# A change to a kernel

A Trainium2 kernel in Tile for eight cores. Each change is traced through the code before it is run; then its result is given, and at the end why.

## The inputs

From the reference program:

~~~python
D_MODEL = 1024
BATCH = 1
SEQ = 512
DEPTH = 2
CHUNK = 64
N_MIXERS = 2
MLSTM_HEADS = 4
MLSTM_DK = 128
MLSTM_DV = 256
CONV_W = 4
POOL_WINDOWS = (2, 4, 8, 16)
POOL_GROUPS = 4
POOL_GW = D_MODEL // POOL_GROUPS
MEM_LEN = 256
XATTN_HEADS = 4
XATTN_HD = D_MODEL // XATTN_HEADS
D_FF = 4 * D_MODEL
N_A = (DEPTH + 1) // 2
N_B = DEPTH // 2
ALPHA = (2 * DEPTH) ** 0.25
BETA = (8 * DEPTH) ** -0.25
LN_EPS = 1e-5
kernel_name = "hybrid_mlstm_pool_memxattn_trunk"
_drawn_inputs = setup_float32
def setup_float32(seed: int = 0) -> dict:
    key = jax.random.key(0)
    ks = jax.random.split(key, 20)
    H = MLSTM_HEADS
    nqk, nv = 2 * H * MLSTM_DK, H * MLSTM_DV
    p_in = nqk + nv + D_MODEL + 2 * H
    nrm = jax.random.normal
    f_bias = jnp.linspace(3.0, 6.0, H, dtype=jnp.float32)
    gate_b = jnp.concatenate([0.1 * nrm(ks[3], (N_A, H)),
                              f_bias[None, :] + 0.1 * nrm(ks[4], (N_A, H))], axis=-1)
    return {
        "x": nrm(ks[0], (BATCH, SEQ, D_MODEL), jnp.float32),
        "mem": nrm(ks[1], (BATCH, MEM_LEN, D_MODEL), jnp.float32),
        "mlstm_w_in": nrm(ks[2], (N_A, D_MODEL, p_in), jnp.float32) * D_MODEL ** -0.5,
        "mlstm_gate_b": gate_b,
        "mlstm_conv_w": nrm(ks[5], (N_A, CONV_W, nqk), jnp.float32) * CONV_W ** -0.5,
        "mlstm_norm_g": 1.0 + 0.02 * nrm(ks[6], (N_A, nv), jnp.float32),
        "mlstm_w_out": nrm(ks[7], (N_A, nv, D_MODEL), jnp.float32) * (nv ** -0.5) * BETA,
        "pool_w": nrm(ks[8], (N_B, POOL_GROUPS, POOL_GW, POOL_GW), jnp.float32) * (POOL_GW ** -0.5) * BETA,
        "pool_scale": 1.0 + 0.02 * nrm(ks[9], (N_B, D_MODEL), jnp.float32),
        "mem_w_kv": nrm(ks[10], (D_MODEL, 2 * D_MODEL), jnp.float32) * D_MODEL ** -0.5,
        "xattn_wq": nrm(ks[11], (DEPTH, D_MODEL, D_MODEL), jnp.float32) * D_MODEL ** -0.5,
        "xattn_wo": nrm(ks[12], (DEPTH, D_MODEL, D_MODEL), jnp.float32) * (D_MODEL ** -0.5) * BETA,
        "mlp_w1": nrm(ks[13], (DEPTH, D_MODEL, D_FF), jnp.float32) * D_MODEL ** -0.5,
        "mlp_b1": 0.01 * nrm(ks[14], (DEPTH, D_FF), jnp.float32),
        "mlp_w2": nrm(ks[15], (DEPTH, D_FF, D_MODEL), jnp.float32) * (D_FF ** -0.5) * BETA,
        "mlp_b2": 0.01 * nrm(ks[16], (DEPTH, D_MODEL), jnp.float32),
        "ln_g": 1.0 + 0.02 * nrm(ks[17], (DEPTH, 3, D_MODEL), jnp.float32),
        "ln_b": 0.02 * nrm(ks[18], (DEPTH, 3, D_MODEL), jnp.float32),
    }
def setup_float32(seed=0):
    import zlib
    import numpy as np
    out = dict(_drawn_inputs(seed))
    spreads = {}
    factors = {'mlstm_norm_g': 26.603, 'pool_scale': 25.277, 'mlp_b1': 8.0, 'mlp_b2': 6.289}
    for name, (base, spread) in spreads.items():
        noise = np.random.default_rng([zlib.crc32(name.encode()), seed]).standard_normal(out[name].shape)
        drawn = base * np.exp(spread * noise) if base else spread * noise
        out[name] = __import__('jax').numpy.asarray(drawn.astype(out[name].dtype))
    for name, factor in factors.items():
        out[name] = (out[name] * factor).astype(out[name].dtype)
    return out
def setup_inputs():
    return {k: jnp.asarray(v).astype(jnp.bfloat16) for k, v in setup_float32(0).items()}
~~~

## The kernel

This version passes the check below.

~~~python
import numpy as np
import ml_dtypes
import concourse.bass as bass
from concourse import mybir
BF = mybir.dt.bfloat16
F32 = mybir.dt.float32
AF = mybir.ActivationFunctionType
OP = mybir.AluOpType
AX = mybir.AxisListType
GROUPS = [list(range(8))]
ALPHA = 4.0 ** 0.25
EPS = 1e-5
MESH = ("core_a", "core_b", "hbm")
def input_shard_spec():
    return {
        "mlp_w1": (None, None, MESH),
        "mlp_b1": (None, MESH),
        "mlp_w2": (None, MESH, None),
    }
def _tables():
    b = np.zeros((8, 80, 4, 64), np.float32)
    t = np.arange(64)
    for pid in range(8):
        for g in range(4):
            w = 2 ** (g + 1)
            cnt = np.minimum(64 * pid + t + 1, w).astype(np.float32)
            for s in range(80):
                d = s - 16
                inside = (d <= t) & (d > t - w) & (64 * pid + d >= 0)
                b[pid, s, g, :] = inside / cnt - (d == t)
    return b.reshape(8 * 80, 256).astype(ml_dtypes.bfloat16)
def kernel(tc, ins, outs):
    nc = tc.nc
    out = outs[0]
    V, S, T, P, Y = nc.vector, nc.scalar, nc.tensor, nc.gpsimd, nc.sync
    i = np.arange(128)
    tri_d = nc.inline_tensor(np.where(i[:, None] > i[None, :], 1e30, 0.0).astype(np.float32), name="c_tri")
    al_hi = np.float32(ALPHA).astype(ml_dtypes.bfloat16)
    al_lo = np.float32(ALPHA - np.float32(al_hi)).astype(ml_dtypes.bfloat16)
    eye = np.eye(128, dtype=np.float32)
    idal_d = nc.inline_tensor(np.concatenate([eye, eye * np.float32(al_hi), eye * np.float32(al_lo)], axis=1).astype(ml_dtypes.bfloat16), name="c_idal")
    band_d = nc.inline_tensor(_tables(), name="c_band")
    pid = Y.partition_id()
    head = pid // 2
    mhalf = pid % 2
    SYNC = mybir.DependencyInfo(mybir.DependencyClass.Sync, mybir.DependencyReason.DATA)
    ET = mybir.EngineType
    with tc.sbuf_pool(name="keep", bufs=1) as kp, tc.psum_pool(name="psum", bufs=8) as pp, tc.manual_schedule(engines={ET.PE, ET.Activation, ET.DVE, ET.Pool}):
        cnt = [0]
        def uniq(n):
            cnt[0] += 1
            return f"{n}_{cnt[0]}"
        def psum(shape, dt=F32):
            return pp.tile(shape, dt, name=uniq("ps"), tag="ps", bufs=7)
        def sb(shape, dt, n, tag=None):
            return kp.tile(shape, dt, name=uniq(n), tag=tag or n, bufs=1)
        chain = []
        def bulk(out, in_, depth=3):
            d = Y.dma_start(out=out, in_=in_)
            if len(chain) >= depth:
                tc.add_manual_dep(d.ins, chain[-depth].ins.name, SYNC, reason="bulk loads in turn")
            chain.append(d)
            return d
        S.preload_act_table_set("softplus")
        ident = sb([128, 128], BF, "ident")
        idal = sb([128, 2, 128], BF, "idal")
        tri = sb([128, 128], F32, "tri")
        ones_b = sb([128, 128], BF, "ones_b")
        ones_m = sb([128, 128], BF, "ones_m")
        one_r = sb([1, 128], BF, "one_r")
        one_f = sb([1, 1], F32, "one_f")
        lnb_c = sb([128, 1], F32, "lnb_c")
        eps_c = sb([128, 1], F32, "eps_c")
        wrm = sb([128, 512], BF, "wrm")
        vr = sb([128, 128], BF, "vr")
        gb = sb([128, 2], BF, "gb")
        zero = sb([128, 512], F32, "zero", "e_0")
        V.memset(wrm[:], 0.5)
        V.memset(vr[:], 0.0)
        V.memset(one_f[:], 1.0)
        V.memset(one_r[:], 1.0)
        V.memset(lnb_c[:], float(np.log(EPS / 2)))
        V.memset(ones_b[:], 1.0)
        V.memset(eps_c[:], EPS)
        V.memset(ones_m[:], 1.0 / 1024)
        P.memset(zero[:], 0.0)
        def warm(n, cols=512):
            pw_ = pp.tile([128, 512], F32, name=uniq("pwarm"), tag="pwarm", bufs=1)
            for _ in range(n):
                T.matmul(pw_[:, 0:cols], wrm[:, 0:128], wrm[:, 0:cols], start=True, stop=True)
        x_sb = sb([128, 4, 1024], BF, "x_sb")
        xf = ins["x"][0]
        Y.dma_start(out=ident[:], in_=idal_d[:, 0:128])
        S.dma_start(out=x_sb[:, 0, :], in_=xf[0:128, :])
        S.dma_start(out=x_sb[:, 1, :], in_=xf[128:256, :])
        S.dma_start(out=x_sb[:, 2:4, :], in_=xf[256:512, :].rearrange("(r p) f -> p r f", p=128))
        wv_ = ins["mlstm_w_in"][0].rearrange("(k p) n -> p k n", p=128)
        wg = sb([128, 8, 2], BF, "wg")
        cwb = sb([4, 2, 128], BF, "cwb")
        wk_s, wq_s, wv_s, wo_s = (sb([128, 8, 128], BF, n) for n in ("wk_s", "wq_s", "wv_s", "wo_s"))
        for g in range(2):
            Y.dma_start(out=wg[:, :, g:g + 1], in_=wv_[:, :, bass.ds(head + (3072 + 4 * g), 1)])
        Y.dma_start(out=cwb[:], in_=ins["mlstm_conv_w"][0].rearrange("j (a n) -> j a n", a=2)[:, :, bass.ds(head * 128, 128)])
        Y.dma_start(out=gb[:], in_=ins["mlstm_gate_b"].rearrange("o (g h) -> o g h", g=2)[:, :, bass.ds(head, 1)].partition_broadcast(128).rearrange("p o g h -> p (o g h)"))
        Y.dma_start(out=wk_s[:], in_=wv_[:, :, bass.ds(head * 128 + 512, 128)])
        Y.dma_start(out=wq_s[:], in_=wv_[:, :, bass.ds(head * 128, 128)])
        Y.dma_start(out=wv_s[:], in_=wv_[:, :, bass.ds(pid * 128 + 1024, 128)])
        Y.dma_start(out=idal[:].rearrange("p a b -> p (a b)"), in_=idal_d[:, 128:384])
        Y.dma_start(out=tri[:], in_=tri_d[:, :])
        lng, lnb = ins["ln_g"], ins["ln_b"]
        Y.dma_start(out=vr[0:48, :], in_=lng.rearrange("l j (c f) -> (l j c) f", f=128))
        Y.dma_start(out=vr[48:96, :], in_=lnb.rearrange("l j (c f) -> (l j c) f", f=128))
        Y.dma_start(out=vr[96:104, :], in_=ins["mlp_b1"].rearrange("l (c f) -> (l c) f", f=128))
        Y.dma_start(out=vr[104:105, :], in_=ins["mlstm_norm_g"][:, bass.ds(pid * 128, 128)])
        chain.append(Y.dma_start(out=wo_s[:], in_=wv_[:, :, bass.ds(pid * 128 + 2048, 128)]))
        mem_sb = sb([128, 1024], BF, "mem_sb")
        bulk(mem_sb[:], ins["mem"][0][bass.ds(mhalf * 128, 128), :])
        wkv = ins["mem_w_kv"].rearrange("(k p) n -> p k n", p=128)
        wkh, wvh = sb([128, 8, 256], BF, "wkh"), sb([128, 8, 256], BF, "wvh")
        wqh, woh = [], []
        def load_qo(l):
            wqh.append(sb([128, 8, 256], BF, f"wqh{l}", "wqh"))
            woh.append(sb([128, 2, 1024], BF, f"woh{l}", "woh"))
            bulk(wqh[l][:], ins["xattn_wq"][l].rearrange("(k p) n -> p k n", p=128)[:, :, bass.ds(head * 256, 256)])
            return lambda: bulk(woh[l][:], ins["xattn_wo"][l][bass.ds(head * 256, 256), :].rearrange("(k p) n -> p k n", p=128))
        wout = sb([128, 8, 1024], BF, "wout")
        wov = ins["mlstm_w_out"][0].rearrange("(k p) n -> p k n", p=128)
        bulk(wkh[:], wkv[:, :, bass.ds(head * 256, 256)])
        then = load_qo(0)
        for c in range(4):
            bulk(wout[:, 2 * c:2 * c + 2, :], wov[:, 2 * c:2 * c + 2, :])
        bulk(wvh[:], wkv[:, :, bass.ds(head * 256 + 1024, 256)])
        then()
        rowp = sb([1, 2, 1536], BF, "rowp")
        b2r, b1r = rowp[:, :, 0:1024], rowp[:, :, 1024:1536]
        w1, w2 = [], []
        def load_w1(l):
            w1.append(sb([128, 8, 512], BF, f"w1{l}", "w10" if l == 0 else "x_sb"))
            v1 = ins["mlp_w1"][l].rearrange("(k p) n -> p k n", p=128)
            for c in range(2):
                bulk(w1[l][:, 4 * c:4 * c + 4, :], v1[:, 4 * c:4 * c + 4, :])
        def load_w2(l):
            w2.append(sb([128, 4, 1024], BF, f"w2{l}", "w20" if l == 0 else "xT"))
            v2 = ins["mlp_w2"][l].rearrange("(k p) n -> p k n", p=128)
            for c in range(2):
                bulk(w2[l][:, 2 * c:2 * c + 2, :], v2[:, 2 * c:2 * c + 2, :])
        warm(12)
        xT = sb([128, 8, 512], BF, "xT")
        def x_tr(r):
            for hf in range(2):
                pt = psum([128, 4, 128], BF)
                for k in range(4):
                    T.transpose(pt[:, k, :], x_sb[:, r, (hf * 4 + k) * 128:(hf * 4 + k + 1) * 128], ident[:])
                if hf == 0:
                    V.tensor_copy(xT[:, 0:4, r * 128:(r + 1) * 128], pt[:])
                else:
                    S.copy(xT[:, 4:8, r * 128:(r + 1) * 128], pt[:])
        x_tr(0)
        WG = sb([128, 8, 2, 64], BF, "WG")
        V.tensor_copy(WG[:], wg[:].unsqueeze(3).to_broadcast([128, 8, 2, 64]))
        x_tr(1)
        x_tr(2)
        pcw = psum([128, 8], BF)
        for a_ in range(2):
            T.transpose(pcw[:, a_ * 4:a_ * 4 + 4], cwb[:, a_, :], ident[0:4, 0:4])
        cwT = sb([128, 8], F32, "cwT")
        V.tensor_scalar(cwT[:], pcw[:], 1.0, None, OP.mult)
        x_tr(3)
        diag = sb([128, 8, 128], BF, "diag")
        for j in (4, 5, 6, 7, 0, 1, 2, 3):
            P.tensor_scalar(diag[:, j, :], ident[:], cwT[:, j:j + 1], None, OP.mult)
        psg = psum([128, 512])
        for k in range(8):
            T.matmul(psg[:], WG[:, k, :, :].rearrange("p a b -> p (a b)"), xT[:, k, :], start=(k == 0), stop=(k == 7))
        gbf = sb([128, 2], F32, "gbf")
        V.tensor_copy(gbf[:], gb[:])
        ngf = sb([128, 1], F32, "ngf")
        V.tensor_scalar(ngf[:], gb[:, 1:2], -1.0, None, OP.mult)
        f1 = lambda n, tag=None: sb([128, 512], F32, n, tag)
        l1, F, a, M = f1("l1"), f1("F"), f1("a"), f1("M")
        S.activation(l1[0:64, :], psg[64:128, :], AF.Softplus, bias=ngf[64:128, :], scale=-1.0)
        S.preload_act_table_set("exp_and_others")
        pus = []
        for ws in (wk_s, wq_s):
            pu = psum([128, 512])
            for k in range(8):
                T.matmul(pu[:], ws[:, k, :], xT[:, k, :], start=(k == 0), stop=(k == 7))
            pus.append(pu)
        us = []
        for qi in range(2):
            u = sb([128, 515], BF, f"u{qi}")
            P.memset(u[:, 0:3], 0.0)
            S.copy(u[:, 3:515], pus[qi][:])
            us.append(u)
        V.tensor_tensor_scan(F[0:64, :], l1[0:64, :], zero[0:64, :], 0.0, OP.add, OP.add)
        V.scalar_tensor_tensor(a[0:64, :], psg[0:64, :], gbf[0:64, 0:1], F[0:64, :], OP.add, OP.add)
        V.tensor_tensor_scan(M[0:64, :], a[0:64, :], a[0:64, :], 0.0, OP.max, OP.max)
        V.tensor_copy(M[64:128, :], M[0:64, :])
        Md = sb([128, 4, 128], F32, "Md")
        V.tensor_tensor(out=Md[:], in0=M[:].rearrange("p (j f) -> p j f", j=4),
                        in1=tri[:].unsqueeze(1).to_broadcast([128, 4, 128]), op=OP.add)
        mm = f1("mm")
        P.tensor_tensor(out=mm[0:64, :], in0=F[0:64, :], in1=M[0:64, :], op=OP.subtract)
        P.tensor_copy(mm[64:128, :], mm[0:64, :])
        qkT = []
        off = [0, 512, 896, 1152]
        W = sb([128, 1280], F32, "W")
        asc = sb([128, 4], F32, "asc")
        def w_exp(j):
            S.activation(W[:, off[j]:off[j] + 128], Md[:, j, :], AF.Exp, scale=-1.0, bias=asc[:, j:j + 1])
            if j < 3:
                S.activation(W[:, off[j] + 128:off[j] + 512 - 128 * j], M[:, (j + 1) * 128:], AF.Exp, scale=-1.0, bias=asc[:, j:j + 1])
        pcs, es = [], []
        for qi, cj in enumerate((4, 0)):
            pc = psum([128, 512])
            for j in range(4):
                T.matmul(pc[:], diag[:, cj + j, :], us[qi][:, j:j + 512], start=(j == 0), stop=(j == 3))
            pcs.append(pc)
        psa = psum([128, 4])
        for j in range(4):
            T.matmul(psa[:, j:j + 1], a[0:1, j * 128:(j + 1) * 128], one_f[:], start=True, stop=True)
        V.tensor_copy(asc[:], psa[:])
        for qi in range(2):
            e = f1(f"e_{qi}")
            S.activation(e[:], pcs[qi][:], AF.Tanh, scale=0.5)
            o_ = sb([128, 512], BF, f"qk{qi}")
            V.scalar_tensor_tensor(o_[:], e[:], 1.0, pcs[qi][:], OP.add, OP.mult)
            qkT.append(o_)
        w_exp(0)
        pvv = psum([128, 4, 128])
        for t in range(4):
            for k in range(8):
                T.matmul(pvv[:, t, :], xT[:, k, t * 128:(t + 1) * 128], wv_s[:, k, :], start=(k == 0), stop=(k == 7))
        kT, qT_ = qkT
        v_sb = sb([128, 4, 128], BF, "v_sb")
        for j in range(1, 4):
            w_exp(j)
        sc = sb([128, 1280], BF, "sc")
        pSs = []
        for j in range(4):
            n = 512 - 128 * j
            pS = psum([128, 512])
            T.matmul(pS[:, 0:n], kT[:, j * 128:(j + 1) * 128], qT_[:, j * 128:], start=True, stop=True)
            pSs.append(pS)
        pso_ = psum([128, 512])
        for k in range(8):
            T.matmul(pso_[:], wo_s[:, k, :], xT[:, k, :], start=(k == 0), stop=(k == 7))
        for j in range(4):
            n = 512 - 128 * j
            V.scalar_tensor_tensor(sc[:, off[j]:off[j] + n], pSs[j][:, 0:n], 0.25 * 128 ** -0.5, W[:, off[j]:off[j] + n], OP.mult, OP.mult)
            if j == 0:
                S.copy(v_sb[:], pvv[:])
        eo = f1("eo", "l1")
        S.activation(eo[:], pso_[:], AF.Tanh, scale=0.5)
        em2 = f1("em2", "a")
        S.activation(em2[:], mm[:], AF.Exp, scale=2.0, bias=lnb_c[:])
        pv = psum([128, 128], BF)
        T.transpose(pv[:], vr[:], ident[:])
        vec = sb([128, 105], F32, "vec")
        V.tensor_copy(vec[:], pv[:, 0:105])
        gb2 = sb([128, 48, 2], BF, "gb2")
        V.tensor_scalar(gb2[:, :, 0], vec[:, 0:48], -1.0, None, OP.mult)
        V.tensor_copy(gb2[:, :, 1], vec[:, 48:96])
        hng = sb([128, 1], F32, "hng")
        V.tensor_scalar(hng[:], vec[:, 104:105], 0.5, None, OP.mult)
        sog = f1("sog", "e_0")
        V.tensor_scalar(sog[:], eo[:], 1.0, hng[:], OP.add, OP.mult)
        pnum, pden = psum([128, 512]), psum([128, 512])
        for j in range(4):
            n = 512 - 128 * j
            T.matmul(pnum[:, j * 128:], v_sb[:, j, :], sc[:, off[j]:off[j] + n], start=(j == 0), stop=(j == 3))
        for j in range(4):
            n = 512 - 128 * j
            T.matmul(pden[:, j * 128:], ones_b[:], sc[:, off[j]:off[j] + n], start=(j == 0), stop=(j == 3))
        hsq = sb([128, 512], BF, "hsq")
        S.activation(hsq[:], pnum[:], AF.Square)
        ysend = sb([128, 8, 128], BF, "ysend")
        V.tensor_tensor(out=ysend[:, :, 0:64], in0=pnum[:].rearrange("p (s f) -> p s f", s=8), in1=sog[:].rearrange("p (s f) -> p s f", s=8), op=OP.mult)
        da = f1("da", "e_1")
        S.activation(da[:], pden[:], AF.Square, scale=float(np.sqrt(EPS / 2)))
        V.tensor_tensor(out=da[:], in0=da[:], in1=em2[:], op=OP.max)
        pssq = psum([128, 512])
        T.matmul(pssq[:], ones_b[:], hsq[:], start=True, stop=True)
        ysent = V.scalar_tensor_tensor(ysend[:, :, 64:128], pssq[:].rearrange("p (s f) -> p s f", s=8), 1.0 / 256, da[:].rearrange("p (s f) -> p s f", s=8), OP.mult, OP.add)
        S.preload_act_table_set("natural_log_exp_and_others")
        x0 = sb([128, 8, 64], BF, "x0")
        Y.dma_start(out=x0[:], in_=xT[:, :, bass.ds(pid * 64, 64)])
        chain.extend([ysent] * 3)
        load_w1(0)
        yr = sb([128, 8, 128], BF, "yr")
        memT = sb([128, 8, 128], BF, "memT")
        KT, VT = sb([128, 2, 128], BF, "KT"), sb([128, 2, 128], BF, "VT")
        ev_eng, last_evac = [0], [None]
        def evac(dst, src, scale=None):
            ev_eng[0] ^= 1
            if ev_eng[0]:
                if scale is None:
                    d = V.tensor_copy(dst, src)
                else:
                    d = V.tensor_scalar(dst, src, scale, None, OP.mult)
            elif scale is None:
                d = S.copy(dst, src)
            else:
                d = S.activation(dst, src, AF.Copy, scale=scale)
            last_evac[0] = d
        def mem_t():
            for hf in range(2):
                pt = psum([128, 4, 128], BF)
                for k in range(4):
                    T.transpose(pt[:, k, :], mem_sb[:, (hf * 4 + k) * 128:(hf * 4 + k + 1) * 128], ident[:])
                evac(memT[:, hf * 4:hf * 4 + 4, :], pt[:])
        def mem_kv(dst, w):
            pk = psum([128, 2, 128])
            for dt in range(2):
                for k in range(8):
                    T.matmul(pk[:, dt, :], w[:, k, dt * 128:(dt + 1) * 128], memT[:, k, :], start=(k == 0), stop=(k == 7))
            evac(dst[:], pk[:])
        wqT = [None, None]
        def q_tr(l):
            wqT[l] = sb([128, 2, 1152], BF, f"wqT{l}", "wqT")
            P.memset(wqT[l][:, :, 1024:1152], 0.0)
            for dt in range(2):
                for hf in range(2):
                    pt = psum([128, 4, 128], BF)
                    for k in range(4):
                        T.transpose(pt[:, k, :], wqh[l][:, hf * 4 + k, dt * 128:(dt + 1) * 128], ident[:])
                    evac(wqT[l][:, dt, hf * 512:(hf + 1) * 512], pt[:].rearrange("p a b -> p (a b)"))
            pb = psum([128, 2, 2])
            for dt in range(2):
                for k in range(8):
                    T.matmul(pb[:, dt, :], wqh[l][:, k, dt * 128:(dt + 1) * 128], gb2[:, l * 24 + k, :], start=(k == 0), stop=(k == 7))
            V.tensor_copy(wqT[l][:, :, 1024:1152].rearrange("p d (c e) -> p d c e", c=2)[:, :, :, 0], pb[:])
        def g_mm(l, cc, sems):
            Gm = sb([128, 9, 128], BF, f"Gm{l}", "Gm")
            for lo, hi in ((0, 4), (4, 8), (8, 9)):
                pg = psum([128, hi - lo, 128])
                for k in range(lo, hi):
                    for dt in range(2):
                        T.matmul(pg[:, k - lo, :], wqT[l][:, dt, k * 128:(k + 1) * 128], KT[:, dt, :], start=(dt == 0), stop=(dt == 1))
                evac(Gm[:, lo:hi, :], pg[:], 1.0 / 16)
                if lo == 0:
                    send_gh(cc, sems[0], Gs[l][0], Gm[:, 0:4, :].rearrange("p a b -> p (a b)"))
            send_gh(cc, sems[1], Gs[l][1], Gm[:, 4:9, :].rearrange("p a b -> p (a b)"))
        def h_mm(l):
            Hm = sb([128, 1024], BF, f"Hm{l}", "Hm")
            for n in range(2):
                ph = psum([128, 512])
                for dt in range(2):
                    T.matmul(ph[:], VT[:, dt, :], woh[l][:, dt, n * 512:(n + 1) * 512], start=(dt == 0), stop=(dt == 1))
                evac(Hm[:, n * 512:(n + 1) * 512], ph[:])
            return Hm
        def send_gh(cc, sem, dst, mine):
            inc = cc.remote_dma_broadcast_einops(dst[:], mine, remote_sem=sem, repeat="R p f -> S p R f")
            cc.wait_inc(sem, inc, acquire=[dst[:]])
        Gs, Hs = [], []
        def gh_tiles(l):
            Gs.append([sb([128, 8, 512], BF, f"Ga{l}", "Ga"), sb([128, 8, 640], BF, f"Gb{l}", "Gb")])
            Hs.append(sb([128, 8, 1024], BF, f"H{l}", "H"))
        gh_tiles(0)
        with tc.collective(replica_groups=GROUPS, shared_outs=[yr[:], Gs[0][0][:], Gs[0][1][:], Hs[0][:]], sems=4) as cc:
            inc = cc.remote_dma_broadcast_einops(yr[:], ysend[:], remote_sem=cc.sems[0], rearrange="R P S F -> S P R F")
            cc.wait_inc(cc.sems[0], inc, acquire=[yr[:]])
            q_tr(0)
            mem_t()
            mem_kv(KT, wkh)
            g_mm(0, cc, cc.sems[1:3])
            mem_kv(VT, wvh)
            yrv = yr[:].rearrange("p (h b) f -> p h b f", h=4)
            sq = sb([128, 4, 64], F32, "sq_y")
            V.tensor_tensor(out=sq[:], in0=yrv[:, :, 0, 64:128], in1=yrv[:, :, 1, 64:128], op=OP.add)
            V.tensor_scalar(sq[:], sq[:], 2.0 ** -60, 2.0 ** 60, OP.max, OP.min)
            S.activation(sq[:], sq[:], AF.Ln)
            S.activation(sq[:], sq[:], AF.Exp, scale=-0.5)
            yn = sb([128, 8, 64], BF, "yn")
            for b in range(2):
                V.tensor_tensor(out=yn[:].rearrange("p (h b) f -> p h b f", h=4)[:, :, b, :], in0=yrv[:, :, b, 0:64], in1=sq[:], op=OP.mult)
            Hm = h_mm(0)
            send_gh(cc, cc.sems[3], Hs[0], Hm[:])
            chain.extend([last_evac[0]] * 3)
        class Rows:
            def __init__(self, nr=64, parts=((0, 4), (4, 6), (6, 8))):
                self.nr, self.parts = nr, parts
                self.t = [psum([128, hi - lo, nr]) for lo, hi in parts]
            def at(self, lo, hi=None):
                for (a_, b_), t_ in zip(self.parts, self.t):
                    if a_ <= lo < b_:
                        return t_[:, lo - a_:(hi or lo + 1) - a_, :], (hi or lo + 1) == b_
        def add_alpha(r, X, bias=None, start=True, parts=None):
            for (lo, hi), t_ in zip(r.parts, r.t):
                if parts and (lo, hi) not in parts:
                    continue
                if bias is not None:
                    for c in range(lo, hi):
                        T.matmul(t_[:, c - lo, :], bias[:, c * 128:(c + 1) * 128], one_r[:, 0:r.nr], start=(start and c == lo), stop=False)
                for i_ in range(2):
                    T.matmul(t_[:], idal[:, i_, :], X[:, lo:hi, :], start=(start and i_ == 0 and bias is None), stop=(not start and i_ == 1))
        def colmm(r, w, xs, X, K=8):
            for c in range(8):
                dst, last = r.at(c)
                first = any(c == lo for lo, hi in r.parts)
                for k in range(K):
                    T.matmul(dst[:, 0, :], w(k, c), xs(k), start=(first and k == 0), stop=False)
                if last:
                    add_alpha(r, X, start=False, parts=[p_ for p_ in r.parts if p_[1] == c + 1])
        class Norm:
            def __init__(self, r, idx, scaled, halves=0):
                self.halves = halves
                self.r, self.nr, self.idx, self.scaled = r, r.nr, idx, scaled
                nr = r.nr
                self.rs = sb([128, 8, 2, 80], BF, "ln_rs")[:, :, :, 0:nr]
                self.rb = self.rs[:, :, 0, :]
                self.rg = sb([128, 8, 64], BF, "ln_rg", f"ln_rg{idx % 2}") if scaled else None
                if halves != 2:
                    self.st = psum([128, 2, nr])
            def gv(self, b_, lo, hi, nr):
                return vec[:, b_ + self.idx * 8 + lo:b_ + self.idx * 8 + hi].unsqueeze(2).to_broadcast([128, hi - lo, nr])
            def take(self, lo, hi):
                src = self.r.at(lo, hi)[0]
                if self.scaled:
                    V.tensor_tensor(out=self.rg[:, lo:hi, :], in0=src, in1=self.gv(0, lo, hi, 64), op=OP.mult)
                    S.activation(self.rs[:, lo:hi, 1, :], src, AF.Square)
                    S.copy(self.rb[:, lo:hi, :], src)
                else:
                    V.tensor_copy(self.rb[:, lo:hi, :], src)
                    S.activation(self.rs[:, lo:hi, 1, :], src, AF.Square)
                def late():
                    if self.halves:
                        self.row_sums(lo, hi, self.halves)
                    if self.halves != 2:
                        for c in range(lo, hi):
                            T.matmul(self.st[:], ones_m[:], self.rs[:, c, :, :], start=(c == 0), stop=(c == 7))
                return late
            def stats(self):
                nr, st = self.nr, self.st
                v = sb([128, 80], F32, "ln_v")[:, 0:nr]
                dup = lambda t: t.unsqueeze(1).to_broadcast([128, 2, nr])
                self.mean = sb([128, 160], F32, "ln_mean")[:, 0:2 * nr].rearrange("p (a b) -> p a b", a=2)
                self.rstd = sb([128, 160], F32, "ln_rstd")[:, 0:2 * nr].rearrange("p (a b) -> p a b", a=2)
                S.activation(v, st[:, 0, :], AF.Square)
                V.tensor_copy(self.mean, dup(st[:, 0, :]))
                V.tensor_tensor(out=v, in0=st[:, 1, :], in1=v, op=OP.subtract)
                V.tensor_scalar(v, v, 0.0, EPS, OP.max, OP.add)
                S.activation(v, v, AF.Ln)
                if self.scaled:
                    self.sd = sb([128, 2, 64], BF, "ln_sd")
                    S.activation(self.sd[64:128, 0, :], v[64:128, :], AF.Exp, scale=0.5)
                    V.tensor_copy(self.sd[0:64, 0, :], self.mean[0:64, 0, :])
                S.activation(self.rstd, dup(v), AF.Exp, scale=-0.5)
            def rr(self):
                return S.activation(self.sd[:, 1, :], self.rstd[:, 0, :], AF.Square)
            def whole(self, X, E=None, lo=0, hi=8):
                E = E or P
                nr = self.nr
                t = sb([128, 8, 80], F32, "ln_t" if E is P else "ln_tv")[:, lo:hi, 0:nr]
                bc = lambda u: u[:, 0, :].unsqueeze(1).to_broadcast([128, hi - lo, nr])
                E.tensor_tensor(out=t, in0=self.rb[:, lo:hi, :], in1=bc(self.mean), op=OP.subtract)
                E.tensor_tensor(out=t, in0=t, in1=bc(self.rstd), op=OP.mult)
                E.tensor_tensor(out=t, in0=t, in1=self.gv(0, lo, hi, nr), op=OP.mult)
                E.tensor_tensor(out=X[:, lo:hi, :], in0=t, in1=self.gv(48, lo, hi, nr), op=OP.add)
            def on_rows(self):
                pm = psum([128, 1])
                T.matmul(pm[:], self.rstd[0:1, :, :].rearrange("p a b -> p (a b)"), one_f[:], start=True, stop=True)
                sr = sb([128, 2], F32, "ln_sr")
                V.tensor_copy(sr[:, 1:2], pm[:])
                return sr
            def row_sums(self, lo, hi, halves):
                if lo == 0:
                    self.pm = psum([128, 2])
                for h in range(halves):
                    for c in range(lo, hi):
                        for j in range(2):
                            T.matmul(self.pm[h * 64:h * 64 + self.nr, j:j + 1], self.rs[:, c, j, :], ones_m[:, 0:1], start=(c == 0 and j == 0), stop=(c == 7 and j == 1))
            def row_stats(self, n, also=None):
                pm, sr = self.pm, sb([128, 3], F32, "ln_sr")
                v = sb([128, 1], F32, "ln_vr")
                V.tensor_copy(sr[0:n, 0:1], pm[0:n, 0:1])
                V.scalar_tensor_tensor(v[0:n, :], sr[0:n, 0:1], sr[0:n, 0:1], pm[0:n, 1:2], OP.mult, OP.subtract)
                if also:
                    also()
                V.tensor_scalar(v[0:n, :], v[0:n, :], -1.0, 0.0, OP.mult, OP.max)
                S.activation(v[0:n, :], v[0:n, :], AF.Ln, bias=eps_c[0:n, :])
                S.activation(sr[0:n, 1:2], v[0:n, :], AF.Exp, scale=-0.5)
                return sr
            def take_all(self, between=None):
                late = None
                for lo, hi in self.r.parts:
                    late = self.take(lo, hi)
                    if between:
                        between(lo, hi, late)
                    else:
                        late()
        def attention(l, r0, idx, hl=None, wn=4):
            G, H = Gs[l], Hs[l]
            nm = Norm(r0, idx, True)
            pS = psum([128, 2, 256])
            def scores(lo, hi):
                for k in range(lo, hi):
                    for hp in range(2):
                        T.matmul(pS[hp * 64:(hp + 1) * 64, :, :].rearrange("p a b -> p (a b)"), nm.rg[:, k, :] if k < 8 else nm.sd[:, 0, :],
                                 G[k // 4 if k < 8 else 1][:, hp * 4:hp * 4 + 4, (k % 4 if k < 8 else 4) * 128:(k % 4 if k < 8 else 4) * 128 + 128], start=(k == 0), stop=(k == 8))
            wait = []
            def part(lo, hi, late):
                if lo == 0:
                    scores(lo, hi)
                else:
                    wait.append((lo, hi))
                late()
            warm(wn)
            nm.take_all(part)
            for p_ in wait:
                scores(*p_)
            nm.stats()
            warm(3)
            scores(8, 9)
            sr = nm.on_rows()
            X = sb([128, 8, 64], BF, "X")
            nm.whole(X)
            r = Rows()
            nmx = sb([128, 2], F32, "nmx")
            for hh in range(2):
                V.tensor_reduce(nmx[:, hh:hh + 1], pS[:, hh, :], AX.X, OP.max, negate=True)
            for hh in range(2):
                V.tensor_scalar(nmx[:, hh:hh + 1], nmx[:, hh:hh + 1], sr[:, 1:2], None, OP.mult)
            Pe = sb([128, 2, 256], BF, "Pe")
            sm, rs = sb([128, 2], F32, "sm"), sb([128, 2], F32, "rsm")
            PT = sb([128, 2, 2, 128], BF, "PT")
            D = sb([128, 2, 128], BF, "D")
            for hh in range(2):
                S.activation(Pe[:, hh, :], pS[:, hh, :], AF.Exp, scale=sr[:, 1:2], bias=nmx[:, hh:hh + 1], accum_out=sm[:, hh:hh + 1])
            if hl:
                hl()
            else:
                warm(5)
            for hh in range(2):
                V.reciprocal(rs[:, hh:hh + 1], sm[:, hh:hh + 1])
                V.tensor_scalar(D[:, hh, :], ident[:], rs[:, hh:hh + 1], None, OP.mult)
            for hh in range(2):
                pP = psum([128, 2, 128])
                for mt in range(2):
                    T.matmul(pP[:, mt, :], Pe[:, hh, mt * 128:(mt + 1) * 128], D[:, hh, :], start=True, stop=True)
                if hh == 0:
                    S.copy(PT[:, hh, :, :], pP[:])
                else:
                    V.tensor_copy(PT[:, hh, :, :], pP[:])
                warm(2)
            order = [0, 1, 4, 5, 2, 3, 6, 7]
            colmm(r, lambda k, c: H[:, order[k], c * 128:(c + 1) * 128],
                  lambda k: PT[:, (order[k] // 2) % 2, order[k] % 2, (order[k] // 4) * 64:(order[k] // 4) * 64 + 64], X)
            return r
        PIECES = [(0, 2), (2, 4), (4, 6), (6, 7), (7, 8)]
        A1s = {}
        def prep_mlp(l):
            gw = sb([128, 8, 128], BF, f"gw{l}", "gw")
            P.memset(gw[:], 0.0)
            P.tensor_copy(gw[:].rearrange("p k (c e) -> p k c e", c=2)[:, :, :, 0], gb2[:, l * 24 + 8:l * 24 + 16, :])
            A1s[l] = sb([128, 512], BF, f"A1{l}", "A1")
            def run():
                pa = psum([128, 512])
                for k in range(8):
                    T.matmul(pa[:], gw[:, k, :], w1[l][:, k, :], start=(k == 0), stop=False)
                T.matmul(pa[:], e64[:], b1r[:, l, :], start=False, stop=True)
                S.copy(A1s[l][:], pa[:])
            return run
        def mlp(l, r0, idx, nr, fill=None):
            np_ = len(PIECES)
            evp = [sb([128, 8, 2, 64], BF, f"ev{p}", ("diag", "e_1", "mm", "e_0")[p]) for p in range(4)]
            STt = sb([128, 8, 2, 64], BF, "STt", "memT")
            src = [sb([128, 8, (hi - lo) * 80], BF, f"src{p}", ("wk_s", "wq_s", "wv_s", "wo_s", "WG")[p])[:, :, 0:(hi - lo) * nr] for p, (lo, hi) in enumerate(PIECES)]
            rcv = [sb([128, 8, (hi - lo) * 80], BF, f"rcv{p}", ("l1", "F", "a", "M", "Md")[p])[:, :, 0:(hi - lo) * nr] for p, (lo, hi) in enumerate(PIECES)]
            h0 = nr - 64
            outs_ = [t[:] for t in evp] + [t for t in rcv] + [STt[:]]
            if l == 0:
                HX = sb([128, 8, 128], BF, "HX", "ysend")
                outs_ += [HX[:]]
            nm = Norm(r0, idx, True)
            with tc.collective(replica_groups=GROUPS, shared_outs=outs_, sems=5 + np_ + (1 if l == 0 else 0)) as cc:
                def send(lo, hi, late):
                    late()
                    for p in range(lo // 2, hi // 2):
                        inc = cc.remote_dma_broadcast_einops(evp[p][:].rearrange("p r a b -> p r (a b)"), nm.rg[:, 2 * p:2 * p + 2, :].rearrange("p a b -> p (a b)"), remote_sem=cc.sems[p], repeat="R p f -> S p R f")
                        cc.wait_inc(cc.sems[p], inc, acquire=[evp[p][:]])
                nm.take_all(send)
                nm.stats()
                rr_ = nm.rr()
                inc = cc.remote_dma_broadcast_einops(STt[:].rearrange("p r a b -> p r (a b)"), nm.sd[:].rearrange("p a b -> p (a b)"), remote_sem=cc.sems[4 + np_], repeat="R p f -> S p R f")
                cc.wait_inc(cc.sems[4 + np_], inc, acquire=[STt[:]])
                if l == 0:
                    Xr = sb([128, 8, 80], BF, "Xr")
                    nm.whole(Xr[:, :, 16:80])
                    hs = sb([128, 8, 16], BF, "hs")
                    P.tensor_copy(hs[:], Xr[:, :, 64:80])
                    inc = cc.remote_dma_broadcast_einops(HX[:], hs[:].rearrange("p a b -> p (a b)"), remote_sem=cc.sems[5 + np_], repeat="R p f -> S p R f")
                    cc.wait_inc(cc.sems[5 + np_], inc, acquire=[HX[:]])
                    Y.dma_start(out=Xr[:, :, 0:16], in_=HX[:, bass.ds((pid + 7) % 8, 1), :].rearrange("p r (a b) -> p (r a) b", a=8))
                    for p, (lo, hi) in enumerate(PIECES):
                        P.memset(src[p][:, 0, :], 0.0)
                    q_tr(1)
                    fill(rr_)
                else:
                    Xr = sb([128, 8, 64], BF, "X")
                    nm.whole(Xr)
                ph = [psum([128, 512]) for _ in range(4)]
                h2 = [sb([128, 512], BF, f"h2{m}", ("u0", "u1", "qk0", "qk1")[m]) for m in range(4)]
                def w1mm(m, k):
                    T.matmul(ph[m][:], w1[l][:, k, m * 128:(m + 1) * 128], evp[k // 2][:, :, k % 2, :], start=(k == 0), stop=False)
                for k in range(6):
                    for m in range(4):
                        w1mm(m, k)
                for m in range(4):
                    for k in (6, 7):
                        w1mm(m, k)
                    T.matmul(ph[m][:], A1s[l][:, m * 128:(m + 1) * 128], STt[:, :, 0, :], start=False, stop=True)
                    hr = sb([128, 512], BF, f"hr{m % 2}", ("v_sb", "hsq")[m % 2])
                    hq = sb([128, 512], BF, f"hq{m % 2}", ("yn", "x0")[m % 2])
                    S.activation(hr[:], ph[m][:], AF.Relu)
                    V.tensor_tensor(out=hq[:].rearrange("p (a b) -> p a b", b=64), in0=hr[:].rearrange("p (a b) -> p a b", b=64), in1=STt[:, :, 1, :], op=OP.mult)
                    V.tensor_tensor(out=h2[m][:], in0=hq[:], in1=hr[:], op=OP.mult)
                pz = {}
                def w2mm(c, k):
                    if c not in pz:
                        pz[c] = psum([128, 512])
                    T.matmul(pz[c][:], w2[l][:, k, c * 128:(c + 1) * 128], h2[k][:], start=(k == 0), stop=(k == 3))
                def z_out(c):
                    p = [j for j, (lo, hi) in enumerate(PIECES) if lo <= c < hi][0]
                    lo, hi = PIECES[p]
                    v = pz[c][:].rearrange("p (s f) -> p s f", s=8)
                    o = (c - lo) * nr
                    cp = S.copy if c % 2 else V.tensor_copy
                    cp(src[p][:, :, o + h0:o + nr], v)
                    if h0:
                        cp(src[p][:, 1:8, o:o + h0], v[:, 0:7, 64 - h0:64])
                    if c == hi - 1:
                        inc = cc.remote_dma_broadcast_einops(rcv[p], src[p], remote_sem=cc.sems[4 + p], rearrange="R P S F -> S P R F")
                        cc.wait_inc(cc.sems[4 + p], inc, acquire=[rcv[p]])
                for k in range(4):
                    for c in range(3):
                        w2mm(c, k)
                for c in range(3):
                    z_out(c)
                for c in range(3, 8):
                    for k in range(4):
                        w2mm(c, k)
                    z_out(c)
            if l == 0:
                gh_tiles(1)
                with tc.collective(replica_groups=GROUPS, shared_outs=[Gs[1][0][:], Gs[1][1][:], Hs[1][:]], sems=3, stream="gh") as cc:
                    g_mm(1, cc, cc.sems[0:2])
                    Hm = h_mm(1)
                    send_gh(cc, cc.sems[2], Hs[1], Hm[:])
            r = Rows(nr)
            add_alpha(r, Xr, b2r[:, l, :])
            ln = Norm(r, idx + 1, False, 1 if l == 0 else 2)
            late = None
            for p, (lo, hi) in enumerate(PIECES):
                dst, last = r.at(lo, hi)
                for rr in range(8):
                    T.matmul(dst, ident[:], rcv[p][:, rr, :].rearrange("p (a b) -> p a b", b=nr), start=False, stop=(rr == 7 and last))
                if last:
                    if late:
                        late()
                    late = ln.take(*[q for q in r.parts if q[1] == hi][0])
            late()
            return ln
        load_w2(0)
        e64 = sb([1, 128], BF, "e64")
        P.memset(e64[:], 0.0)
        P.memset(e64[:, 64:65], 1.0)
        pre0 = prep_mlp(0)
        r = Rows()
        colmm(r, lambda k, c: wout[:, k, c * 128:(c + 1) * 128], lambda k: yn[:, k, :], x0)
        Y.dma_start(out=b2r, in_=ins["mlp_b2"][:, :].unsqueeze(0))
        Y.dma_start(out=b1r, in_=ins["mlp_b1"][:, :].unsqueeze(0))
        load_qo(1)()
        pw = sb([128, 8, 256], BF, "pw", "wkh")
        psc = sb([128, 1024], BF, "psc", "wvh")
        band = sb([80, 4, 64], BF, "band")
        r = attention(0, r, 0)
        pws = sb([128, 8, 256], BF, "pws", "W")
        def fold_pool(gp):
            sl = slice(gp * 2, gp * 2 + 2)
            V.tensor_tensor(out=pws[:, sl, :], in0=pw[:, sl, :], in1=psc[:, gp * 256:(gp + 1) * 256].unsqueeze(1).to_broadcast([128, 2, 256]), op=OP.mult)
            V.tensor_tensor(out=pws[:, sl, :], in0=pws[:, sl, :], in1=vec[:, 16 + gp * 2:18 + gp * 2].unsqueeze(2).to_broadcast([128, 2, 256]), op=OP.mult)
        def fill0(last):
            pre0()
            chain.extend([last] * 3)
            bulk(pw[:], ins["pool_w"][0].rearrange("g (k p) n -> p (g k) n", p=128))
            bulk(psc[:], ins["pool_scale"][0].partition_broadcast(128))
            bulk(band[:].rearrange("p a b -> p (a b)"), band_d[bass.ds(pid * 80, 80), :])
            load_w1(1)
            load_w2(1)
            for ch in range(2):
                bulk(gfin[ch * 64:(ch + 1) * 64, 0, :], lng[1, 2, ch * 512:(ch + 1) * 512].partition_broadcast(64))
                bulk(gfin[ch * 64:(ch + 1) * 64, 1, :], lnb[1, 2, ch * 512:(ch + 1) * 512].partition_broadcast(64))
            for j in range(4):
                fold_pool(j)
        gfin = sb([128, 2, 512], BF, "gfin", "sc")
        ln = mlp(0, r, 1, 80, fill0)
        xr = sb([80, 1024], BF, "xr")
        dT = sb([128, 8, 64], BF, "dT")
        pts = []
        for n in range(2):
            pt = psum([80, 4, 128], BF)
            for c in range(4):
                T.transpose(pt[:, c, :], ln.rb[:, n * 4 + c, :], ident[:])
            pts.append(pt)
        warm(6)
        sr = ln.row_stats(80)
        V.scalar_tensor_tensor(sr[0:80, 2:3], sr[0:80, 0:1], -1.0, sr[0:80, 1:2], OP.mult, OP.mult)
        V.tensor_scalar(xr[:, 0:512], pts[0][:].rearrange("p a b -> p (a b)"), sr[0:80, 0:1], sr[0:80, 1:2], OP.subtract, OP.mult)
        S.activation(xr[:, 512:1024], pts[1][:].rearrange("p a b -> p (a b)"), AF.Identity, scale=sr[0:80, 1:2], bias=sr[0:80, 2:3])
        ln.stats()
        X80 = sb([128, 8, 80], BF, "X80")
        ln.whole(X80, P, 0, 4)
        ln.whole(X80, V, 4, 8)
        for n in range(2):
            pD = psum([128, 4, 64])
            for c in range(4):
                T.matmul(pD[:, c, :], xr[:, (n * 4 + c) * 128:(n * 4 + c + 1) * 128], band[:, (n * 4 + c) // 2, :], start=True, stop=True)
            S.copy(dT[:, n * 4:n * 4 + 4, :], pD[:])
        warm(4)
        r = Rows()
        for (lo, hi), t_ in zip(r.parts, r.t):
            for c in range(lo, hi):
                g = c // 2
                for kk in range(2):
                    T.matmul(t_[:, c - lo, :], pws[:, g * 2 + kk, (c % 2) * 128:(c % 2 + 1) * 128], dT[:, g * 2 + kk, :], start=(kk == 0 and c == lo), stop=False)
        warm(4)
        add_alpha(r, X80[:, :, 16:80], start=False)
        r = attention(1, r, 3, prep_mlp(1))
        ln = mlp(1, r, 4, 64)
        fin = [sb([128, 8, 256], BF, f"fin{n}", ("wqh", "woh")[n]) for n in range(2)]
        xo = [sb([128, 256], BF, f"xo{n}") for n in range(2)]
        ov = out[0].rearrange("(r q) (c n f) -> n c q r f", q=64, c=2, n=2)
        pts = []
        for n in range(2):
            pt = psum([128, 2, 128], BF)
            for c in range(2):
                for ch in range(2):
                    T.transpose(pt[ch * 64:(ch + 1) * 64, c, :], ln.rb[:, ch * 4 + n * 2 + c, :], ident[:])
            pts.append(pt)
        ft = [sb([128, 256], F32, f"fin_t{n}") for n in range(2)]
        sr = ln.row_stats(128)
        for n in range(2):
            V.scalar_tensor_tensor(ft[n][:], pts[n][:].rearrange("p a b -> p (a b)"), sr[:, 0:1], gfin[:, 0, n * 256:(n + 1) * 256], OP.subtract, OP.mult)
        with tc.collective(replica_groups=GROUPS, shared_outs=[t[:] for t in fin], sems=2) as cc:
            for n in range(2):
                V.scalar_tensor_tensor(xo[n][:], ft[n][:], sr[:, 1:2], gfin[:, 1, n * 256:(n + 1) * 256], OP.mult, OP.add)
                inc = cc.remote_dma_broadcast_einops(fin[n][:], xo[n][:], remote_sem=cc.sems[n], repeat="R p f -> S p R f")
                cc.wait_inc(cc.sems[n], inc, acquire=[fin[n][:]])
        for n in range(2):
            for ch in range(2):
                (Y if ch == 0 else S).dma_start(out=ov[n, ch], in_=fin[n][ch * 64:(ch + 1) * 64, :, :])
~~~

## The check

Each version is built for the chip and then run in the instruction-level simulator with its race detector on. The run must end, and the outputs must be finite and agree with the reference within bounds. A version can fail by a data race, a semaphore race, a deadlock, NaN or inf, wrong values, a read of memory that it has not written, or a refusal by the build. The simulator fills memory that was never written with NaN and refuses most reads of bytes that still belong to an earlier tile. Tile gives a tile its slot at its first write; tiles of one tag take their slots in the order in which the code first writes them, while other ready work may be reordered; a deadlock over slots is found when the kernel is built.

## Change 1, to the kernel above

~~~diff
--- before.py
+++ after.py
@@ -2,6 +2,7 @@
 import ml_dtypes
 import concourse.bass as bass
 from concourse import mybir
+from concourse.libnrt import PhysicalAddress, get_dma_mask_from_physical, logical_to_physical_core_id
 BF = mybir.dt.bfloat16
 F32 = mybir.dt.float32
 AF = mybir.ActivationFunctionType
@@ -745,8 +746,17 @@
         with tc.collective(replica_groups=GROUPS, shared_outs=[t[:] for t in fin], sems=2) as cc:
             for n in range(2):
                 V.scalar_tensor_tensor(xo[n][:], ft[n][:], sr[:, 1:2], gfin[:, 1, n * 256:(n + 1) * 256], OP.mult, OP.add)
-                inc = cc.remote_dma_broadcast_einops(fin[n][:], xo[n][:], remote_sem=cc.sems[n], repeat="R p f -> S p R f")
-                cc.wait_inc(cc.sems[n], inc, acquire=[fin[n][:]])
+            for arm in tc.SwitchCoreId([ET.Pool]):
+                rank = arm.logical % 8
+                first = arm.logical - rank
+                phys = [logical_to_physical_core_id(first + r, arm.node_id_4, trn_type="TRN2") for r in range(8)]
+                assert phys[rank] == arm.pa.phys and {p // 8 for p in phys} == {arm.pa.phys // 8}
+                masks = [get_dma_mask_from_physical(p, phys[0]) for p in phys]
+                to = PhysicalAddress.from_phys(phys[0], node_id=arm.node_id_4)
+                for n in range(2):
+                    cc.remote_dma(fin[n][:, rank, :], xo[n][:], remote_sem=cc.sems[n], pid=to.pnc, routing_id=to.rid, dma_engine_mask=masks[rank])
+                    if rank == 0:
+                        cc.wait_inc(cc.sems[n], sum(m.bit_count() for m in masks), acquire=[fin[n][:]])
         for n in range(2):
             for ch in range(2):
                 (Y if ch == 0 else S).dma_start(out=ov[n, ch], in_=fin[n][ch * 64:(ch + 1) * 64, :, :])
~~~

### Trace

1. The diff, hunk by hunk, without judgement.
   - Import: adds `PhysicalAddress`, `get_dma_mask_from_physical`, `logical_to_physical_core_id`.
   - Last collective: removes, for n = 0 and 1, `cc.remote_dma_broadcast_einops(fin[n][:], xo[n][:], ..., repeat="R p f -> S p R f")` and the unconditional `cc.wait_inc(cc.sems[n], inc, acquire=[fin[n][:]])`.
   - Same place: adds a per-core switch on Pool with `rank`, `phys`, `masks`, `to`, and in each arm two `cc.remote_dma(fin[n][:, rank, :], xo[n][:], ...)` aimed at `phys[0]`. `wait_inc` stands under `if rank == 0`.
   - Unchanged but dependent: the four output DMAs that read `fin[n][ch * 64:(ch + 1) * 64, :, :]`.

2. Shapes of the new transfer. `xo[n]` is [128, 256] bf16, 512 bytes per partition. `fin[n]` is [128, 8, 256] bf16, 4096 bytes per partition, and `fin[n][:, rank, :]` is [128, 256]. Source and destination match for rank 0 (elements 0 to 255), rank 3 (768 to 1023) and rank 7 (1792 to 2047). The eight slabs are disjoint and together fill `fin[n]`. Both sides start on 512-byte multiples and step the partition through dim 0 only. The shape question closes on these numbers.

3. Space and tags. `fin0` takes tag `wqh`, also held by `wqh0` and `wqh1`, each [128, 8, 256] bf16 = 4096 bytes. `fin1` takes tag `woh`, held by `woh0` and `woh1`, each [128, 2, 1024] bf16 = 4096 bytes. No slot grows. The last reader of `wqh1` is `q_tr(1)` inside the first `mlp`, and the last reader of `woh1` is `h_mm(1)`. Both precede the final collective by a long way. What lies in those bytes when `fin` arrives is the layer 1 slices of `xattn_wq` and `xattn_wo`, put there by `load_qo(1)()`.

4. Operands of the new instruction. SBUF to SBUF between cores, bf16 to bf16, no PSUM. The arm runs on Pool, which issues remote transfers and needs no PSUM. How the builder encodes `pid`, `routing_id` and `dma_engine_mask` is not in the printed lines, nor is the body of `SwitchCoreId`; nothing is concluded from them.

5. Does `xo[n]` exist before it is sent? Both `V.scalar_tensor_tensor(xo[n][:], ft[n][:], sr[:, 1:2], gfin[:, 1, ...])` now run in a first loop, ahead of the switch. In the switch n = 0 reads `xo[0]` and n = 1 reads `xo[1]`, under the names written. `ft` comes from `pts`, `sr` and `gfin` as before. The read is a traced dependency of VectorE write to Pool DMA, so Tile orders it.

6. Semaphore count on rank 0. Each sender uses `masks[rank]`, the mask from its own physical core to `phys[0]`. The waiter uses `sum(m.bit_count() for m in masks)` over the same eight masks. If each engine in a mask adds one, eight senders deliver exactly that sum on core 0's `cc.sems[0]`, and again on `cc.sems[1]`. The Trainium skill's DMA page says a semaphore counts the engines a DMA runs on, each posting its increment after its data; whether this remote call posts one per mask bit is builder behaviour that is not printed. For n = 0 and n = 1 different semaphores are used, so one slab set cannot fill the other's count. On this reading rank 0 waits for all 2 x 8 slabs, and its output DMAs then read complete tiles.

7. Could rank 0's wait block its own send? For n = 0 the arm of rank 0 issues `remote_dma` and then `wait_inc(cc.sems[0])`, and only after that its send for n = 1. The other ranks' arms hold no `wait_inc`, so their sends for n = 0 do not depend on rank 0's later send. No cycle can be seen. The assertions run at build time on values of the topology and do not change data.

8. What do ranks 1 to 7 receive? By hand for core 1: its arm has `rank == 1`, `to` built from `phys[0]`, and `fin[0][:, 1, :]` names an address on core 0. Core 2's arm targets `phys[0]`, core 7's arm targets `phys[0]`. Every destination is core 0; the loop over `r in range(8)` builds lists only and issues no transfer. So core 1's own `fin[0]` and `fin[1]` get zero slabs out of eight. The same holds for cores 2 to 7. In the removed code `repeat="R p f -> S p R f"` brought all eight slabs to every core.

9. Does any other line write `fin` on core 1? Its name occurs in its allocation, in `shared_outs=[t[:] for t in fin]`, in the destination of `cc.remote_dma`, in rank 0's `acquire`, and in the output DMAs. There is no memset, local copy or local DMA into it. `shared_outs` announces a destination and carries no data. Thus the bytes of `fin` on cores 1 to 7 are never written under that tile.

10. Does any line keep cores 1 to 7 from reading it? The closing loop is `for n in range(2): for ch in range(2): (Y if ch == 0 else S).dma_start(out=ov[n, ch], in_=fin[n][ch * 64:(ch + 1) * 64, :, :])`. It stands outside the switch and has no condition on the core. On core 1, n = 0, ch = 0 reads partitions 0 to 63, all eight slabs, from the slot of tag `wqh`; n = 1, ch = 1 reads partitions 64 to 127 from the slot of tag `woh`. All four DMAs on each of seven cores read bytes whose last writer was `wqh1` or `woh1`.

11. Could it be harmless because only core 0's output is compared? The printed lines do not say which cores' outputs are compared. The rule on reads applies to the read itself: the simulator refuses most reads of bytes that still belong to an earlier tile, whatever happens to the destination. The `wqh1` and `woh1` data is finite weights, so if the read were let through, the result on those cores would be weights in place of the normalised rows. That would be wrong values only if they are compared.

12. Removed waits. The unconditional acquire also ordered the output DMAs after arrival on ranks 1 to 7. With nothing arriving there, its absence leaves no unordered write on those cores; the fault is the missing write rather than a race.

13. Weighing. Rank 0's path closes on matching slabs and the mask sum. On ranks 1 to 7 the stale read is certain on every schedule, and comes at the output DMAs. Wrong values rank after it, since they need the read to be allowed. A pass would need the stale tile to be tolerated and those outputs ignored. The forecast is a refused read of another tile's data.

Verdict before the run: it reads memory that it has not written, or goes out of bounds (chance of passing: 21 in 100).

### Result

The version read memory that it had not written, or went out of bounds.

~~~text
concourse.bass_interp.WorkerFailure: Worker process crashed during simulation: 2 (exit code 1), 3 (exit code 1), 4 (exit code 1), 5 (exit code 1), 6 (exit code 1), 7 (exit code 1), 8 (exit code 1)
Worker 2 raised RuntimeError: Attempt to read data for sbuf tensor fin0_333_1842 (id: 213) accessed memory that's potentially conflicting with
- wqh1_120_666 (line 57, id: 82)
(The other workers' errors are in this exception's `raised`, and on stderr.)
~~~

## Trying a fix

Step 10 found this: worker 2's fin0_333_1842 (id 213) is read over wqh1_120_666 (id 82), the earlier tile of tag wqh. Workers 2 to 8 are named, matching ranks 1 to 7. Only rank 0 receives slabs; with no other write of `fin` on the other ranks, only rank 0 may issue the output DMAs.

~~~diff
--- before.py
+++ after.py
@@ -758,5 +758,7 @@
                     if rank == 0:
                         cc.wait_inc(cc.sems[n], sum(m.bit_count() for m in masks), acquire=[fin[n][:]])
-        for n in range(2):
-            for ch in range(2):
-                (Y if ch == 0 else S).dma_start(out=ov[n, ch], in_=fin[n][ch * 64:(ch + 1) * 64, :, :])
+        for arm in tc.SwitchCoreId([ET.Pool]):
+            if arm.logical % 8 == 0:
+                for n in range(2):
+                    for ch in range(2):
+                        P.dma_start(out=ov[n, ch], in_=fin[n][ch * 64:(ch + 1) * 64, :, :])
~~~

Cores 1 to 7 no longer read fin, and core 0 reads it only after both announced counts, since a dependent behind the join waits for the largest total. The Pool reads come after both sends, so none of their waits stands before a send. New risks are the empty arms of ranks 1 to 7, DMAs issued from Pool in a switch, and outputs of cores 1 to 7 left unwritten, which fails if those are compared. A wrong mask sum could also show now. Chance of passing: 66 in 100.

The patched version passed the check.

The pass confirms the guarded stores and core 0's two counts, and suggests that the outputs of cores 1 to 7 are not compared; it was not run on a chip. The patch cures the fault: no core reads a tile that it never received. It gives up any output from those seven cores and the split of the stores between `Y` and `S`. The stores could likely also stand in the first switch's rank 0 arm, after both sends.

## Why change 1 failed

The rule that decides the case comes from the check: most reads of bytes that still belong to an earlier tile are refused, those of the output DMAs here among them, whatever is done with the data. Before the change, `repeat="R p f -> S p R f"` pushed all eight slabs to every core, so the unconditional stores were legal.

By the code, a chip would likely be unharmed where only core 0's output is used: the other cores would store old weights (not run).

The trace in hindsight. The forecast was right, by the real cause. Steps 8 to 10 decided it.

Step 7 is false: "issues `remote_dma` and then `wait_inc(cc.sems[0])`, and only after that its send for n = 1". Without `block_collective=True` this `wait_inc` executes nothing, so it does not hold back rank 0's send for n = 1; later users of `acquire` wait. The absence of a cycle stands.

Step 12 is wrong that the wait is absent on ranks 1 to 7. A reader after the switch waits for the largest count announced over the arms, and the join pads the other arms up to it. In the failing version the output DMAs there therefore still wait, and the padding meets that wait although no slab arrives; that the fault is a missing write and not a race stands.

The recounts hold: 512-byte slabs, 4096-byte tiles, four output DMAs on each of seven cores. Step 6's one increment per mask bit rested on unprinted behaviour; the patched version ends with right values, which agrees with it. Step 11's doubt is settled as far as the refused read goes; the patched version stores nothing on cores 1 to 7 and passes, which suggests that their outputs are not compared.

To carry over. When a broadcast to all cores becomes sends to one core, check every later read of the destination on the other cores: it needs either a condition on the core or an earlier write of that tile there, local or from a peer. A local write only makes the read legal; it does not bring the missing data.
